# Reordering the first two products of FFN blocks 0 and 1 around the hand-over from output projection to feed-forward

A Trainium2 kernel in Tile, reviewed for correctness before it was run.

## The reference

~~~python
import jax, jax.numpy as jnp
from jax import lax
import numpy as np
D_MODEL = 1024
BATCH = 1
SEQ = 1024
DEPTH = 1
EXPAND = 2
D_MIX = EXPAND * D_MODEL
HEAD_DIM = 64
D_SSD = D_MIX // 2
D_SB = D_MIX - D_SSD
N_SSD_HEADS = D_SSD // HEAD_DIM
N_SB_HEADS = D_SB // HEAD_DIM
SSD_GROUPS = 2
SSD_STATE = 128
CONV_WIDTH = 4
D_CONV = D_SSD + 2 * SSD_GROUPS * SSD_STATE
SSD_CHUNK = 128
SB_BLOCK = 128
D_FF = -(-8 * D_MODEL // (3 * 256)) * 256
N_MOD = 6
EPS = 1e-6
IN_SPLITS = [int(s) for s in np.cumsum([D_SSD, D_CONV, N_SSD_HEADS, D_SB, D_SB])]
D_IN_PROJ = IN_SPLITS[-1] + D_SB
kernel_name = "hymba_ssd_stickbreaking_adaln_block"
def rms_norm(x, w):
    xf = x.astype(jnp.float32)
    y = xf * lax.rsqrt(jnp.mean(xf * xf, axis=-1, keepdims=True) + EPS)
    return (y * w.astype(jnp.float32)).astype(x.dtype)
def causal_depthwise_conv(u, w, b):
    out = lax.conv_general_dilated(
        u, w[:, None, :], window_strides=(1,), padding=[(CONV_WIDTH - 1, 0)],
        dimension_numbers=("NWC", "WIO", "NWC"), feature_group_count=u.shape[-1])
    return out + b
def ssd_chunked(x, dt, a, b_mat, c_mat):
    bsz, seq, n_heads, p = x.shape
    g, n = b_mat.shape[2], b_mat.shape[3]
    e = n_heads // g
    nc, t = seq // SSD_CHUNK, SSD_CHUNK
    xg = (x * dt[..., None]).reshape(bsz, nc, t, g, e, p)
    a_dt = jnp.moveaxis((a * dt).reshape(bsz, nc, t, g, e), 2, -1)
    a_cs = jnp.cumsum(a_dt, axis=-1)
    bm = b_mat.reshape(bsz, nc, t, g, n)
    cm = c_mat.reshape(bsz, nc, t, g, n)
    idx = jnp.arange(t)
    causal = idx[:, None] >= idx[None, :]
    seg = a_cs[..., :, None] - a_cs[..., None, :]
    decay = jnp.exp(jnp.where(causal, seg, -jnp.inf))
    scores = jnp.einsum("bclgn,bcsgn->bcgls", cm, bm)
    y_diag = jnp.einsum("bcgls,bcgels,bcsgep->bclgep", scores, decay, xg)
    decay_states = jnp.exp(a_cs[..., -1:] - a_cs)
    states = jnp.einsum("bclgn,bcgel,bclgep->bcgepn", bm, decay_states, xg)
    chunk_decay = jnp.exp(a_cs[..., -1])
    def step(carry, inp):
        st, dec = inp
        return carry * dec[..., None, None] + st, carry
    init = jnp.zeros_like(states[:, 0])
    _, prev_states = lax.scan(step, init, (jnp.moveaxis(states, 1, 0), jnp.moveaxis(chunk_decay, 1, 0)))
    prev_states = jnp.moveaxis(prev_states, 0, 1)
    y_off = jnp.einsum("bclgn,bcgepn,bcgel->bclgep", cm, prev_states, jnp.exp(a_cs))
    return (y_diag + y_off).reshape(bsz, seq, n_heads, p)
def ssd_mixer(z, xbc, dt_raw, conv_w, conv_b, dt_bias, a_log, d_skip, norm_w):
    bsz, seq, _ = z.shape
    f32 = jnp.float32
    xbc = jax.nn.silu(causal_depthwise_conv(xbc, conv_w, conv_b)).astype(f32)
    xs = xbc[..., :D_SSD]
    bm = xbc[..., D_SSD:D_SSD + SSD_GROUPS * SSD_STATE].reshape(bsz, seq, SSD_GROUPS, SSD_STATE)
    cm = xbc[..., D_SSD + SSD_GROUPS * SSD_STATE:].reshape(bsz, seq, SSD_GROUPS, SSD_STATE)
    xh = xs.reshape(bsz, seq, N_SSD_HEADS, HEAD_DIM)
    dt = jax.nn.softplus(dt_raw.astype(f32) + dt_bias.astype(f32))
    a = -jnp.exp(a_log.astype(f32))
    y = ssd_chunked(xh, dt, a, bm, cm) + d_skip.astype(f32)[:, None] * xh
    y = y.reshape(bsz, seq, D_SSD) * jax.nn.silu(z.astype(f32))
    yg = y.reshape(bsz, seq, SSD_GROUPS, D_SSD // SSD_GROUPS)
    yg = yg * lax.rsqrt(jnp.mean(yg * yg, axis=-1, keepdims=True) + EPS)
    return (yg.reshape(bsz, seq, D_SSD) * norm_w.astype(f32)).astype(z.dtype)
def stick_breaking_mixer(q, k, v, q_norm_w, k_norm_w):
    bsz, seq, _ = q.shape
    f32 = jnp.float32
    q = rms_norm(q.reshape(bsz, seq, N_SB_HEADS, HEAD_DIM), q_norm_w).astype(f32).transpose(0, 2, 1, 3)
    k = rms_norm(k.reshape(bsz, seq, N_SB_HEADS, HEAD_DIM), k_norm_w).astype(f32).transpose(0, 2, 1, 3)
    vh = v.reshape(bsz, seq, N_SB_HEADS, HEAD_DIM).astype(f32).transpose(0, 2, 1, 3)
    scale = HEAD_DIM ** -0.5
    outs = []
    for blk in range(seq // SB_BLOCK):
        start, end = blk * SB_BLOCK, (blk + 1) * SB_BLOCK
        qb, kp, vp = q[:, :, start:end], k[:, :, :end], vh[:, :, :end]
        logits = jnp.einsum("bhqd,bhkd->bhqk", qb, kp) * scale
        t_pos = start + jnp.arange(SB_BLOCK)
        s_pos = jnp.arange(end)
        strict = s_pos[None, :] < t_pos[:, None]
        log_rem = jnp.where(strict, jax.nn.log_sigmoid(-logits), 0.0)
        log_between = lax.cumsum(log_rem, axis=3, reverse=True) - log_rem
        weights = jnp.where(strict, jnp.exp(jax.nn.log_sigmoid(logits) + log_between), 0.0)
        outs.append(jnp.einsum("bhqk,bhkd->bhqd", weights, vp))
    o = jnp.concatenate(outs, axis=2)
    return o.transpose(0, 2, 1, 3).reshape(bsz, seq, D_SB).astype(v.dtype)
def setup_inputs(seed: int = 0) -> dict:
    key = jax.random.key(seed)
    ks = jax.random.split(key, 24)
    f32 = jnp.float32
    nrm = lambda k, shape, s: jax.random.normal(k, shape, f32) * s
    dt0 = jnp.exp(jax.random.uniform(ks[8], (DEPTH, N_SSD_HEADS), f32,
                                     float(np.log(1e-3)), float(np.log(1e-1))))
    dt_bias = dt0 + jnp.log(-jnp.expm1(-dt0))
    return {
        "x": nrm(ks[0], (BATCH, SEQ, D_MODEL), 1.0),
        "c": nrm(ks[1], (BATCH, D_MODEL), 1.0),
        "w_ada": nrm(ks[2], (DEPTH, D_MODEL, N_MOD * D_MODEL), 0.5 * D_MODEL ** -0.5),
        "b_ada": nrm(ks[3], (DEPTH, N_MOD * D_MODEL), 0.01),
        "norm1_w": 1.0 + nrm(ks[4], (DEPTH, D_MODEL), 0.02),
        "w_in": nrm(ks[5], (DEPTH, D_MODEL, D_IN_PROJ), D_MODEL ** -0.5),
        "conv_w": nrm(ks[6], (DEPTH, CONV_WIDTH, D_CONV), CONV_WIDTH ** -0.5),
        "conv_b": nrm(ks[7], (DEPTH, D_CONV), 0.01),
        "dt_bias": dt_bias,
        "a_log": jnp.log(jax.random.uniform(ks[9], (DEPTH, N_SSD_HEADS), f32, 1.0, 16.0)),
        "d_skip": 1.0 + nrm(ks[10], (DEPTH, N_SSD_HEADS), 0.02),
        "ssd_norm_w": 1.0 + nrm(ks[11], (DEPTH, D_SSD), 0.02),
        "q_norm_w": 1.0 + nrm(ks[12], (DEPTH, HEAD_DIM), 0.02),
        "k_norm_w": 1.0 + nrm(ks[13], (DEPTH, HEAD_DIM), 0.02),
        "w_out": nrm(ks[14], (DEPTH, D_MIX, D_MODEL), D_MIX ** -0.5),
        "norm2_w": 1.0 + nrm(ks[15], (DEPTH, D_MODEL), 0.02),
        "w_gate": nrm(ks[16], (DEPTH, D_MODEL, D_FF), D_MODEL ** -0.5),
        "w_up": nrm(ks[17], (DEPTH, D_MODEL, D_FF), D_MODEL ** -0.5),
        "w_down": nrm(ks[18], (DEPTH, D_FF, D_MODEL), D_FF ** -0.5),
    }
def reference(x, c, w_ada, b_ada, norm1_w, w_in, conv_w, conv_b, dt_bias, a_log, d_skip,
              ssd_norm_w, q_norm_w, k_norm_w, w_out, norm2_w, w_gate, w_up, w_down):
    cond = jax.nn.silu(c)
    for layer in range(DEPTH):
        mod = (cond @ w_ada[layer] + b_ada[layer])[:, None, :]
        sh1, sc1, g1, sh2, sc2, g2 = jnp.split(mod, N_MOD, axis=-1)
        h = rms_norm(x, norm1_w[layer]) * (1.0 + sc1) + sh1
        proj = h @ w_in[layer]
        z, xbc, dt_raw, q, k, v = jnp.split(proj, IN_SPLITS, axis=-1)
        y_ssd = ssd_mixer(z, xbc, dt_raw, conv_w[layer], conv_b[layer], dt_bias[layer],
                          a_log[layer], d_skip[layer], ssd_norm_w[layer])
        y_sb = stick_breaking_mixer(q, k, v, q_norm_w[layer], k_norm_w[layer])
        mix = jnp.concatenate([y_ssd, y_sb], axis=-1) @ w_out[layer]
        x = x + g1 * mix
        h = rms_norm(x, norm2_w[layer]) * (1.0 + sc2) + sh2
        ffn = (jax.nn.silu(h @ w_gate[layer]) * (h @ w_up[layer])) @ w_down[layer]
        x = x + g2 * ffn
    return x
_drawn_inputs = setup_inputs
def setup_inputs(seed=0):
    import zlib
    import numpy as np
    out = dict(_drawn_inputs(seed))
    spreads = {}
    factors = {'b_ada': 4.602,
     'norm1_w': 8.0,
     'conv_b': 47.218,
     'd_skip': 64.0,
     'ssd_norm_w': 24.376,
     'q_norm_w': 8.0,
     'k_norm_w': 8.0,
     'norm2_w': 8.0}
    for name, (base, spread) in spreads.items():
        noise = np.random.default_rng([zlib.crc32(name.encode()), seed]).standard_normal(out[name].shape)
        drawn = base * np.exp(spread * noise) if base else spread * noise
        out[name] = __import__('jax').numpy.asarray(drawn.astype(out[name].dtype))
    for name, factor in factors.items():
        out[name] = (out[name] * factor).astype(out[name].dtype)
    return out
~~~

## The kernel before

This version gave wrong values:

~~~text
output 0 (1, 1024, 1024): relative error 3.376e-01 (under 2e-2 is asked for); farthest at (0, 953, 2): 152.91513061523438 for 75.3446044921875
~~~

Parts that the change does not touch are left out, as marked.

~~~python
from contextlib import ExitStack
import concourse.bass as bass
import concourse.tile as tile
from concourse import mybir
from concourse.masks import make_identity
F32 = mybir.dt.float32
F32R = mybir.dt.float32r
I32 = mybir.dt.int32
AF = mybir.ActivationFunctionType
ALU = mybir.AluOpType
PSUM = bass.MemoryType.PSUM
DRAM = bass.MemoryType.DRAM
P = 128
S = 1024
D = 1024
KT = D // P
TB = S // P
H = 16
HD = 64
NG = 2
DFF = 2816
NFF = DFF // P
EPS = 1e-6
RSQRT_MAGIC = 1597463007.0
def build(tc, t, dbg=None, stop=None):
# ... lines 26 to 30 left out
    def after(inst, earlier):
        tc.add_manual_dep(inst.ins, earlier.ins.name,
# ... lines 33 to 57 left out
    const = st.enter_context(tc.tile_pool(name="const", bufs=1))
    dram = st.enter_context(tc.tile_pool(name="dram", bufs=1, space=DRAM))
    xbc_s = dram.tile([NG, 6, P, S], F32, name="xbc_s")
    g1_s = dram.tile([1, D], F32, name="g1_s")
    csT_s = dram.tile([P, P], F32, name="csT_s")
    yssd_s = dram.tile([TB, P, KT, P], F32, name="yssd_s")
    ysb_s = dram.tile([TB, 2, 2, HD, KT, P], F32, name="ysb_s")
    x1_s = dram.tile([TB, P, D], F32, name="x1_s")
    a_s = dram.tile([NFF, P, S], F32, name="a_s")
    ident = const.tile([P, P], F32, name="ident")
    make_identity(nc, ident)
    ones = const.tile([P, P], F32, name="ones")
    nc.gpsimd.memset(ones, 1.0)
    tri = const.tile([P, P], F32, name="tri")
    nc.gpsimd.affine_select(out=tri, in_=ones, compare_op=ALU.is_ge, fill=0.0, base=0,
                            pattern=[[1, P]], channel_multiplier=-1)
    sfx = const.tile([P, P], F32, name="sfx")
    nc.gpsimd.affine_select(out=sfx, in_=ones, compare_op=ALU.is_ge, fill=0.0, base=-1,
                            pattern=[[-1, P]], channel_multiplier=1)
    cols0 = const.tile([P, 80], F32, name="cols0")
    cols1 = const.tile([P, 62], F32, name="cols1")
# ... lines 79 to 82 left out
    cond = const.tile([P, KT], F32, name="cond")
    modT = const.tile([P, 16], F32, name="modT")
    sc2 = const.tile([P, KT], F32, name="sc2")
    yssq = const.tile([P, NG * TB], F32, name="yssq")
    sh2 = modT[:, 0:8]
    tiny = st.enter_context(tc.tile_pool(name="tiny", bufs=2))
    def rsqrt(n, src, scale, tag, eng=None):
        e = eng or nc.vector
        v = tiny.tile([P, max(n, 4)], F32, tag=tag + "v", name="rs_v")[:, 0:n]
        y = tiny.tile([P, max(n, 4)], F32, tag=tag + "y", name="rs_y")[:, 0:n]
        u = tiny.tile([P, max(n, 4)], F32, tag=tag + "u", name="rs_u")[:, 0:n]
# ... lines 94 to 106 left out
    def ada_acc(pool, j, acctag, accbufs, rawtag, rawbufs, gp=False):
        c0 = 2 * D + 512 * j
        acc = pool.tile([P, 512], F32, tag=acctag, bufs=accbufs, name="acc")
        for k in range(KT):
            raw = pool.tile([P, 512], F32, tag=rawtag, bufs=rawbufs, name="adaraw")
# ... lines 112 to 127 left out
    apool = st.enter_context(tc.tile_pool(name="apool", bufs=16))
    def page(name):
        return apool.tile([P, S], F32R, tag="page", name=name)
# ... lines 131 to 134 left out
    psz = ssd.enter_context(tc.tile_pool(name="psz", bufs=2, space=PSUM))
    pss = ssd.enter_context(tc.tile_pool(name="pss", bufs=2, space=PSUM))
    xwp = xw.enter_context(tc.tile_pool(name="xwp", bufs=3, side="right"))
    psx = xw.enter_context(tc.tile_pool(name="psx", bufs=2, space=PSUM, side="right"))
    xw_tiles = {}
    pcount = [0]
    def ps(name, tag=None):
        pcount[0] += 1
        return pss.tile([P, 512], F32, tag=tag or "ab"[pcount[0] & 1], name=name)
    def load_x_weights(g, b, compute=True):
        fb = [4 * g, 4 * g + 1, 4 * g + 2, 4 * g + 3, 8 + g, 10 + g][b]
        c0 = D + fb * P
        raw = xwp.tile([P, KT, P], F32, tag="xraw", bufs=2, name="xraw")
        hi = xwp.tile([P, KT, P], F32R, tag="xhi", name="xhi")
        lo = xwp.tile([P, KT, P], F32R, tag="xlo", name="xlo")
# ... lines 150 to 163 left out
    def x_block(g, b, res=None):
        if res is None:
            res = [psx.tile([P, 512], F32, tag="px", name="px") for half in range(2)]
# ... lines 167 to 170 left out
        u = xwp.tile([P, S + 3], F32, tag="xu", bufs=2, name="xu")
# ... lines 172 to 174 left out
        v = xwp.tile([P, S], F32, tag="xv", bufs=2, name="xv")
# ... lines 176 to 182 left out
    with tc.tile_pool(name="start", bufs=1) as sp:
        xt = [sp.tile([P, D], F32, name=f"xt{i}") for i in range(TB)]
# ... lines 185 to 187 left out
        def ada_load(j, k4):
            r = sp.tile([P, 4, 2, 256], F32, tag="ada_raw", bufs=5, name="ada_raw")
# ... lines 190 to 198 left out
        rows0 = sp.tile([80, P], F32, name="rows0")
# ... lines 200 to 214 left out
        rows1 = sp.tile([62, P], F32, name="rows1")
# ... lines 216 to 226 left out
        ssq = sp.tile([P, TB], F32, name="ssq")
        def norm(i0, engs, small=None):
            n = len(engs)
            for i in range(i0, i0 + n):
                junk = sp.tile([P, D], F32, tag="junk", name="junk")
# ... lines 232 to 240 left out
        def ada_sum(j):
            acc = sp.tile([P, 512], F32, tag="acc", bufs=2, name="acc")
# ... lines 243 to 250 left out
        def ada_cols0(j, acc):
# ... lines 252 to 254 left out
            shc[j] = sp.tile([P, 2], F32, tag="shc", bufs=4, name="shc")
            scc[j] = sp.tile([P, 2], F32, tag="scc", bufs=4, name="scc")
# ... lines 257 to 260 left out
        def turn_h(k, half):
# ... lines 262 to 265 left out
            hf = sp.tile([P, 512], F32, tag="hf", bufs=3, name="hf")
# ... lines 267 to 270 left out
        first = {4: [psx.tile([P, 512], F32, tag="px", name="px") for half in range(2)],
                 5: [psz.tile([P, 512], F32, tag="pz", name="px") for half in range(2)],
# ... lines 273 to 330 left out
    zp = ssd.enter_context(tc.tile_pool(name="zp", bufs=1))
    dtp = ssd.enter_context(tc.tile_pool(name="dtp", bufs=1))
    dtx = ExitStack()
    dtt = dtx.enter_context(tc.tile_pool(name="dtt", bufs=1))
    CH = TB * H
    dtw = dtt.tile([P, KT, H], F32, name="dtw")
    dma(out=dtw, in_=kview(w_in, 2560, H))
    dtw2 = dtt.tile([P, KT, 2 * H], F32R, name="dtw2")
    nc.scalar.copy(dtw2[:, :, 0:H], dtw)
    lo_of(dtw2[:, :, H:], dtw, dtw2[:, :, 0:H])
    dtu = dtt.tile([2 * H, S], F32, name="dtu")
# ... lines 342 to 348 left out
    sel = dtt.tile([2 * H, H], F32, name="sel")
# ... lines 350 to 353 left out
    bc16 = dtp.tile([P, 3, H], F32, name="bc16")
# ... lines 355 to 357 left out
    def pos_exp(out, x, n, tag):
        a = dtt.tile([P, n], F32, tag="pe_a", name="pe_a")
# ... lines 360 to 363 left out
    av = dtt.tile([P, H], F32, name="av")
    pos_exp(av, bc16[:, 1], H, "a")
    dtv = dtp.tile([P, CH], F32, name="dtv")
    dd = dtt.tile([P, CH], F32, name="dd")
# ... lines 368 to 370 left out
    ab = dtt.tile([P, CH], F32, name="ab")
    nc.vector.scalar_tensor_tensor(out=ab, in0=dd, scalar=-1.0, in1=dd, op0=ALU.mult, op1=ALU.min)
    ee = dtt.tile([P, CH], F32, name="ee")
    pos_exp(ee, ab, CH, "e")
    ts_ = dtt.tile([P, CH], F32, name="ts_")
# ... lines 376 to 378 left out
    s2 = dtt.tile([P, CH], F32, name="s2")
# ... lines 380 to 386 left out
    adt = dtt.tile([P, CH], F32, name="adt")
# ... lines 388 to 394 left out
    g1row = dtp.tile([1, D], F32, name="g1row")
# ... lines 396 to 403 left out
    STEPS = ((0, 4), (2,), (1,))
# ... lines 405 to 431 left out
    cs = dtp.tile([P, CH], F32, name="cs")
    nc.vector.tensor_copy(cs, pcs[:, 0:CH])
    ex3 = dtp.tile([P, 3 * CH], F32, name="ex3")
# ... lines 435 to 439 left out
    csT = dtt.tile([P, CH], F32, name="csT")
# ... lines 441 to 451 left out
    sq = ssd.enter_context(tc.tile_pool(name="sq", bufs=2, reuse_waits="tile"))
    def load_z_weights(g):
        res = []
        for k in range(KT):
            raw = zp.tile([P, 512], F32, tag="zraw", bufs=3, name="zraw")
            w = zp.tile([P, 2, 512], F32R, tag="zw", bufs=8, name="zw")
# ... lines 458 to 466 left out
    def ssd_front(g, c, prev):
        hc = slice(c * H + g * 8, c * H + g * 8 + 8)
        xc = sq.tile([P, 6, P], F32, tag="xc", bufs=2, name="xc")
        dma(out=xc, in_=xbc_s[g, :, :, c * P:(c + 1) * P].rearrange("b p t -> p b t"))
        BT, CT = xc[:, 4], xc[:, 5]
# ... lines 472 to 474 left out
        btok = sq.tile([P, P], F32, tag="btok", name="btok")
        nc.scalar.copy(btok, pt[:, 0:P])
        scT = sq.tile([P, P], F32, tag="scT", name="scT")
# ... lines 478 to 481 left out
        xdt = sq.tile([P, 512], F32, tag="xdt", name="xdt")
        nc.vector.tensor_tensor(out=h8(xdt), in0=h8(px), in1=hb(dtv[:, hc]), op=ALU.mult)
        yy = sq.tile([P, 512], F32, tag="yy", bufs=4, name="yy")
        nc.vector.tensor_tensor(out=h8(yy), in0=h8(px), in1=hb(dskip[:, g * 8:g * 8 + 8]), op=ALU.mult)
        if c + 1 < TB:
            xdd = sq.tile([P, 512], F32, tag="xdd", bufs=1, name="xdd")
            nc.vector.tensor_tensor(out=h8(xdd), in0=h8(xdt), in1=hb(edec[:, hc]), op=ALU.mult)
        if prev is not None:
            pyo = ps("pyo", "b")
            mm(pyo, CT, prev, True, True)
            yo = sq.tile([P, 512], F32, tag="yo", bufs=1, name="yo")
# ... lines 493 to 495 left out
        if c + 1 < TB:
            pst = ps("pst", "b")
            mm(pst, btok, xdd, True, True)
            new = sq.tile([P, 512], F32, tag="state", name="state")
# ... lines 500 to 512 left out
    def ssd_diag(g, c, scT, xdt, yy):
        pyd = ps("pyd", "b")
        for q in range(2):
            seg = sq.tile([P, 4, P], F32, tag="seg", bufs=3, name="seg")
# ... lines 517 to 528 left out
    def ssd_gate(g, c, zw, yy):
        tok = slice(c * P, (c + 1) * P)
        pz = psz.tile([P, 512], F32, tag="pz", name="pz")
        for k in range(KT):
            mm3(pz, hh[k][:, tok], hl[k][:, tok], zw[k][:, 0], zw[k][:, 1], k == 0, k == KT - 1)
        sz = sq.tile([P, 512], F32, tag="sz", bufs=2, name="sz")
# ... lines 535 to 540 left out
        yt = sq.tile([P, 4, P], F32, tag="yt", bufs=1, name="yt")
# ... lines 542 to 557 left out
    SC = 2
# ... lines 559 to 566 left out
    apw = aw.enter_context(tc.tile_pool(name="apw", bufs=9, side="right"))
    psp = aw.enter_context(tc.tile_pool(name="psp", bufs=2, side="right", space=PSUM))
    aw2 = ExitStack()
    apr = aw2.enter_context(tc.tile_pool(name="apr", bufs=1, side="right"))
    NP = H // 2
    SLOT0, CL, FL0, FL, FT0, LAG, LAGS, LAGQ, SHIFT, D0, E0, C0 = 150, 0.5, 0.0, 0.5, 0.2, 2, 0.1, 0.2, 0.0, 0.14, 0.0, -0.25
    A0T, A0D = 0.01, 0.14
    WD = -6
    WT = (7.18, 7.22, 7.26, 7.4, 7.7, 7.98, 7.99, 8.0)
    NQS = 4
    CA = 3 * P
    w_pages, kp_t, qs_t, v_t = {}, {}, {}, {}
    w_raw = {}
    def qkv_load(p, k):
        raw = w_raw[p, k] = apr.tile([P, 3, P], F32, tag="wraw", bufs=5, name="wraw")
# ... lines 582 to 586 left out
    def qkv_split(p, k):
        rf = w_raw[p, k].rearrange("p a c -> p (a c)")
        w = apw.tile([P, 2, 3 * P], F32R, tag="wp", bufs=9, name="wp")
# ... lines 590 to 612 left out
    def apool_(name, bufs=1, **kw):
        return at.enter_context(tc.tile_pool(name=name, bufs=bufs, reuse_waits="tile", **kw))
    pgq = st.enter_context(tc.tile_pool(name="pgq", bufs=4, reuse_waits="tile"))
# ... lines 616 to 620 left out
    def page_q(tag, name):
        return pgq.tile([P, S], F32R, tag=tag, name=name)
# ... lines 623 to 626 left out
    pr_tiles = [ap1.tile([P, S + 4], F32, name=f"pr{i}") for i in range(2)]
    for q in pr_tiles:
        nc.gpsimd.memset(q[:, S:S + 1], 0.0)
    idz = ap1.tile([P, S], F32, name="idz")
    nc.gpsimd.memset(idz[:, 0:S - P], 0.0)
    nc.gpsimd.tensor_copy(idz[:, S - P:], ident)
    def qkv_unit(p, u):
# ... lines 634 to 636 left out
        raw = apr.tile([P, 2, 384], F32, tag="qkraw", bufs=4, name="qkraw")
        vt = apv.tile([P, 2, 2, P], F32R, tag="vt", bufs=8, name="vt")
# ... lines 639 to 641 left out
        def project(t2, k):
            if k == 0:
                pps[t2] = psp.tile([P, 512], F32, tag="pp", name="pp")
# ... lines 645 to 669 left out
        sqv = apr.tile([P, 2, 4, HD], F32, tag="sqv", bufs=1, name="sqv")
        nc.scalar.activation(sqv.rearrange("p t a d -> p t (a d)"), raw[:, :, 0:256], AF.Square)
        red = tiny.tile([P, 8], F32, tag="qkred", name="qkred")
# ... lines 673 to 682 left out
        pq = psq.tile([P, 512], F32, tag="pq", name="pq")
# ... lines 684 to 706 left out
    class Step:
# ... lines 708 to 710 left out
        def logits(self, m):
# ... lines 712 to 714 left out
            if m == 0 or self.parts[m - 1][0] != qb:
                self.be = ap2.tile([P, S], F32, tag="be", bufs=4, name="be")
# ... lines 717 to 720 left out
            pl = psl.tile([P, 512], F32, tag="pl", name="pl")
# ... lines 722 to 731 left out
        def turn(self, jp):
            i, ws = self.i, self.ws
            pt = pst_.tile([P, 512], F32, tag="pt", name="ptw")
# ... lines 735 to 742 left out
            wh = ap2.tile([P, 512], F32R, tag="wth", bufs=3, name="wth")
            wl = ap2.tile([P, 512], F32R, tag="wtl", bufs=3, name="wtl")
# ... lines 745 to 747 left out
        def sums(self, jp):
            p, i, hd = self.p, self.i, self.hd
            if jp == 0:
                self.pa = psa.tile([P, 512], F32, tag="pa", name="pa")
# ... lines 752 to 761 left out
            if jp == i:
                yt = ap2.tile([P, 2, P], F32, tag="yth", bufs=2, name="yth")
# ... lines 764 to 815 left out
    def a0_load(i):
        if not y_pages:
            y_pages.extend(page("y_page").rearrange("p (k c) -> p k c", c=P) for _ in range(8))
            x1_pages.extend(apool.tile([P, D], F32, tag="page", name="x1") for _ in range(TB))
# ... lines 820 to 825 left out
    def a0_block(i):
# ... lines 827 to 829 left out
        for g in range(NG):
            po = psp.tile([P, 512], F32, tag="pp", name="poa")[:, 0:CA]
# ... lines 832 to 855 left out
    NA = (D - CA) // 2
    wa, wa_pool = {}, []
    def wa_weight(k):
        w = page_q("kp" if k < 2 or k > 5 else "qs", "wa")
        raw = wa_pool[0].tile([P, 2, NA], F32, tag="waraw", name="waraw")
        dma(out=raw, in_=w_out[k * P:(k + 1) * P, CA:].rearrange("p (a c) -> p a c", a=2))
        last = y_pages[(0, 3, 6)[k // 3]].rearrange("p k c -> p (k c)")[:, k % 3 * NA:k % 3 * NA + NA]
        hi2 = w[:, 0:2 * NA].rearrange("p (a c) -> p a c", a=2)
        def split(ct=None):
            if ct is None:
                nc.scalar.activation(hi2, raw, AF.Copy, scale=ssdnT[:, k:k + 1])
                ct = 0
            hi, lo = hi2[:, ct], (w[:, 2 * NA:3 * NA], last)[ct]
            nc.vector.scalar_tensor_tensor(out=lo, in0=raw[:, ct], scalar=ssdnT[:, k:k + 1],
                                           in1=f32(hi), op0=ALU.mult, op1=ALU.subtract)
            wa[ct, k] = hi, lo
        return split
    yr = rsqrt(NG * TB, yssq, 1.0 / 512, "yn", nc.gpsimd)
    atoms = []
    for p in range(NP):
        atoms += attention_atoms(p, p == NP - 1)
        for u in range(4):
            atoms += unit_atoms(p, u)
    atoms += a0_atoms()
    atoms.sort(key=lambda a: a[0])
    end = 1 + max(n for n, a in enumerate(atoms) if a[2:] == ("unit",))
    for a in atoms[:end]:
        chain["on"] = a[0] >= C0
        a[1]()
    aw2.close()
    oww = ExitStack()
    wa_pool.append(oww.enter_context(tc.tile_pool(name="owp", bufs=8, side="right", reuse_waits="tile")))
    rest, splits = atoms[end:], {}
    for k in range(KT):
        rest.append((WT[k], lambda k=k: splits.update({k: wa_weight(k)})))
        rest.append((WT[k] + 0.06, lambda k=k: splits[k]()))
    rest.sort(key=lambda a: a[0])
    for a in rest:
        a[1]()
    for k in range(KT):
        splits[k](1)
    chain["on"] = False
    oww.close()
    aw.close()
    ou = ExitStack()
    op1 = ou.enter_context(tc.tile_pool(name="op1", bufs=2, side="right", reuse_waits="tile"))
    pso = ou.enter_context(tc.tile_pool(name="pso", bufs=2, side="right", space=PSUM))
    if "ysb" in dbg:
        dma(out=dbg["ysb"], in_=ysb_s)
    if stop == "ysb":
        at.close(); ou.close(); st.close(); return
    def y_tiles():
        raw = op1.tile([P, KT, P], F32, tag="yraw", bufs=2, name="yraw")
        hi = op1.tile([P, KT, P], F32R, tag="yhi", name="yhi")
        lo = op1.tile([P, KT, P], F32R, tag="ylo", name="ylo")
        return raw, hi, lo
    def y_ssd(i):
        raw, hi, lo = y_tiles()
        y_hl[i] = hi, lo
        def split():
            dma(out=raw, in_=yssd_s[i])
            nc.scalar.copy(hi, raw)
            lo_of(lo, raw, hi)
        return split
    split0 = y_ssd(0)
    xt_t = {}
    def x_load(i):
        xt_t[i] = op1.tile([P, D], F32, tag="xt", bufs=2, name="xt2")
        dma(out=xt_t[i], in_=x_d[i * P:(i + 1) * P, :])
    g1b = op1.tile([P, D], F32, tag="g1b", bufs=1, name="g1b")
    def out_weights(k, c0, hi, lo):
        raw = op1.tile([P, 512], F32, tag="oraw", bufs=3, name="oraw")
        dma(out=raw, in_=w_out[D + k * P:D + (k + 1) * P, c0:c0 + 512])
        nc.vector.tensor_tensor(out=raw, in0=raw, in1=g1b[:, c0:c0 + 512], op=ALU.mult)
        nc.scalar.copy(hi, raw)
        lo_of(lo, raw, hi)
        return hi, lo
    def out_mm(hi, lo, w, ct, n, ks=range(KT)):
        po = (pso if n == 512 else psg).tile([P, 512], F32, tag="po" if n == 512 else "gu", name="po")[:, 0:n]
        for k in ks:
            mm3(po, hi[:, k], lo[:, k], *w[ct, k], k == ks[0], k == ks[-1])
        return po
    at.close()
    psr = st.enter_context(tc.tile_pool(name="psr", bufs=2, space=PSUM, reuse_waits="tile"))
    psg = st.enter_context(tc.tile_pool(name="psg", bufs=4, space=PSUM, reuse_waits="tile"))
    ou2 = ExitStack()
    opp = ou2.enter_context(tc.tile_pool(name="opp", bufs=1))
    wb = {}
    def out_a(m, i):
        for ct in range(2):
            xo = x1[i][:, CA + ct * NA:CA + ct * NA + NA]
            for g in range(NG):
                po = out_mm(*y_hl[i], wa, ct, NA, range(4 * g, 4 * g + 4))
                if g == 0:
                    nc.scalar.activation(xo, po, AF.Copy, scale=yr[:, i:i + 1])
                else:
                    nc.vector.scalar_tensor_tensor(out=xo, in0=po, scalar=yr[:, TB + i:TB + i + 1], in1=xo,
                                                   op0=ALU.mult, op1=ALU.add)
        nc.gpsimd.tensor_tensor(out=x1[i], in0=x1[i], in1=g1b, op=ALU.mult)
        for n in (2 * m, 2 * m + 1):
            ct, k = n // KT, n % KT
            k = k ^ 4 if ct == 0 else k
            early = ct == 0 and k < 4
            w = opp.tile([P, S], F32R, tag="wb0" if early else "wb", bufs=4 if early else 12, name="wb")
            wb[ct, k] = out_weights(k, ct * 512, w[:, 0:512], w[:, 512:])
    def x_add(i):
        nc.gpsimd.tensor_tensor(out=x1[i], in0=x1[i], in1=xt_t[i], op=ALU.add)
    def y_load(i, eng=nc.gpsimd):
        raw, hi, lo = y_tiles()
        rb = op1.tile([P, KT, P], F32, tag="yraw", bufs=2, name="rb")
        for hd in range(2):
            dma(out=raw[hd * HD:hd * HD + HD], in_=ysb_s[i, hd, 0])
            dma(out=rb[hd * HD:hd * HD + HD], in_=ysb_s[i, hd, 1])
        eng.tensor_tensor(out=raw, in0=raw, in1=rb, op=ALU.add)
        nc.scalar.copy(hi, raw)
        lo_of(lo, raw, hi)
        return hi, lo
    blocks = (7, 6, 0, 1, 2, 3, 4, 5)
    dma(out=g1b, in_=g1_s.broadcast_to([P, D]))
    split0()
    for m, i in enumerate(blocks):
        if 1 <= m < 6:
            y_ssd(m)()
        if m == TB - 1:
            y_hl[0] = y_load(0, nc.vector)
        out_a(m, i)
        x_load(i)
        x_add(i)
    hf2 = [[page_q(tag, "hf2").bitcast(F32) for k in range(KT // 2)] for tag in ("kp", "qs")]
    chain["on"], chain["last"] = True, None
    right = {}
    def right_op(name, make):
        right[name] = [[make(name + "h") for _ in range(2)], [make(name + "l") for _ in range(2)]]
    right_op("B11", page)
    right_op("B21", page)
    def b_norm(i):
        h = op1.tile([P, D], F32, tag="xt", bufs=2, name="hn")
        ssq = tiny.tile([P, 2], F32, tag="n2ssq", name="n2ssq")
        for ct in range(2):
            cs_ = slice(ct * 512, ct * 512 + 512)
            po = out_mm(*y_hl[i], wb, ct, 512)
            xo = x1[i][:, cs_]
            nc.vector.tensor_tensor(out=xo, in0=xo, in1=po, op=ALU.add)
            nc.scalar.activation(h[:, cs_], xo, AF.Square, accum_out=ssq[:, ct:ct + 1])
            if i == TB - 1 and ct == 0:
                for f in range(2):
                    gate_weights0(f)
        nc.vector.tensor_tensor(out=ssq[:, 0:1], in0=ssq[:, 0:1], in1=ssq[:, 1:2], op=ALU.add)
        r = rsqrt(1, ssq[:, 0:1], 1.0 / D, "n2")
        nc.scalar.activation(h[:, 0:512], x1[i][:, 0:512], AF.Copy, scale=r)
        nc.vector.tensor_scalar(out=h[:, 512:], in0=x1[i][:, 512:], scalar1=r, scalar2=None, op0=ALU.mult)
        dma(out=x1_s[i], in_=x1[i])
        return h
    def b_turn(i, h):
        o = i % 4 * P
        half = i // 4
        v = lambda t_: t_.rearrange("p (a c) -> p a c", a=2)[:, :, o:o + P]
        for k4 in range(0, KT, 4):
            pt = psr.tile([P, 512], F32, tag="pr", name="pt2")
            for k in range(k4, k4 + 4):
                tr(pt[:, (k - k4) * P:(k - k4 + 1) * P], h[:, k * P:(k + 1) * P])
            for k in range(k4, k4 + 4):
                nc.scalar.activation(hf2[half][k // 2][:, k % 2 * 512 + o:k % 2 * 512 + o + P],
                                     pt[:, (k - k4) * P:(k - k4 + 1) * P], AF.Identity,
                                     scale=sc2[:, k:k + 1], bias=sh2[:, k:k + 1])
            if half == 0:
                hi, lo = right["B11" if k4 == 0 else "B21"]
                for q in range(2):
                    src = v(hf2[0][k4 // 2 + q])
                    nc.vector.tensor_copy(v(hi[q]), src)
                    lo_of(v(lo[q]), src, v(hi[q]))
    gw0 = {}
    def gate_weights0(f):
        raw = op1.tile([P, KT, P], F32, tag="yraw", bufs=2, name="graw0")
        dma(out=raw, in_=kview(w_gate, f * P, P))
        hi, lo = (opp.tile([P, S], F32R, tag="wb0", bufs=4, name="gw0").rearrange("p (k c) -> p k c", k=KT)
                  for _ in range(2))
        nc.scalar.copy(hi, raw)
        lo_of(lo, raw, hi)
        for n, name in enumerate(("A11", "A12")):
            gw0[f, name] = hi[:, 4 * n:4 * n + 4], lo[:, 4 * n:4 * n + 4]
    MADE = {"M1": ("A11", "B11"), "M6": ("S2", "T2"), "M2": ("A12", "B21"), "M5": ("S1", "T1"),
            "M7": ("S3", "T3"), "M3": ("S4", "B22"), "M4": ("A22", "T4")}
    BANK = {"M1": "Z", "M2": "Z", "M6": "X", "M7": "X", "M4": "X", "M5": "Y", "M3": "Y"}
    OPENS = ("M1", "M6", "M5")
    left, banks, post = {}, {}, {}
    def product(f, m):
        a, b = MADE[m]
        bank = BANK[m]
        if m in OPENS:
            banks[f, bank] = psg.tile([P, 512], F32, tag="gu", name="p" + bank)
        hi, lo = left[f, a]
        bh, bl = right[b]
        for k in range(4):
            s = slice(k % 2 * 512, k % 2 * 512 + 512)
            mm3(banks[f, bank], hi[:, k], lo[:, k], bh[k // 2][:, s], bl[k // 2][:, s],
                m in OPENS and k == 0, k == 3, True)
    h = None
    for i in range(TB):
        if i + 1 < TB:
            y_hl[i + 1] = y_load(i + 1)
        hn = b_norm(i)
        if i:
            b_turn(i - 1, h)
        h = hn
    left.update(gw0)
    for m in ("M1", "M2"):
        for f in range(2):
            product(f, m)
    b_turn(TB - 1, h)
    ou2.close()
    ou.close()
    ff2 = ExitStack()
    psd = ff2.enter_context(tc.tile_pool(name="psd", bufs=2, space=PSUM, side="right"))
    fp2 = ff2.enter_context(tc.tile_pool(name="fp2", bufs=2, reuse_waits="tile"))
    def page_n(name):
        return fp2.tile([P, S], F32R, tag="np", bufs=12, name=name)
    def small(tag, bufs, name):
        return fp2.tile([P, 512], F32, tag=tag, bufs=bufs, name=name)
    raws = {}
    def weights_load(f, names=("A11", "A21", "A22", "A12")):
        for name in names:
            w, k4 = (w_gate if name[1] == "1" else w_up), 4 * (name[2] == "2")
            raw = raws[f, name] = fp2.tile([P, 4, P], F32, tag="raw", bufs=8, name="raw")
            dma(out=raw, in_=kview(w, f * P, P)[:, k4:k4 + 4])
    wcount = [0]
    def split_left(f, name, src, make):
        w = make("wl").rearrange("p (h k c) -> p h k c", h=2, k=4)
        nc.scalar.copy(w[:, 0], src)
        lo_of(w[:, 1], src, w[:, 0])
        left[f, name] = w[:, 0], w[:, 1]
    def page_w(name):
        wcount[0] += 1
        return page_q("kp" if wcount[0] & 1 else "qs", name)
    def weight_steps(f):
        raw = lambda n: raws[f, n]
        s = {}
        def combine(name, a, b, op):
            s[name] = fp2.tile([P, 4, P], F32, tag="s", bufs=4, name="s")
            nc.vector.tensor_tensor(out=s[name], in0=a, in1=b, op=op)
        def whole(name):
            if (f, name) not in left:
                split_left(f, name, raw(name), page_w)
        def s12():
            combine("S1", raw("A21"), raw("A22"), ALU.add)
            combine("S2", s["S1"], raw("A11"), ALU.subtract)
        def s34():
            combine("S3", raw("A11"), raw("A21"), ALU.subtract)
            combine("S4", raw("A12"), s["S2"], ALU.subtract)
        return [lambda: whole("A11"), s12, lambda: split_left(f, "S2", s["S2"], page_w), lambda: whole("A12"),
                lambda: split_left(f, "S1", s["S1"], page_w), s34, lambda: split_left(f, "S3", s["S3"], page_w),
                lambda: split_left(f, "S4", s["S4"], page_w), lambda: whole("A22")]
    def finish(f, m):
        z, x, y = (banks.get((f, n)) for n in "ZXY")
        add = lambda out, a, b: nc.vector.tensor_tensor(out=out, in0=a, in1=b, op=ALU.add)
        if m == "M1":
            post[f, "t"] = small("t", 4, "t1")
            nc.scalar.copy(post[f, "t"], z)
        elif m == "M2":
            post[f, "g"] = small("g", 4, "sg")
            nc.scalar.activation(post[f, "g"], z, AF.Silu)
        elif m == "M6":
            post[f, "p"] = small("p", 2, "sp")
            add(post[f, "p"], post[f, "t"], x)
        elif m == "M5":
            post[f, "q"] = small("q", 3, "sq_")
            add(post[f, "q"], post[f, "t"], y)
        elif m == "M7":
            add(post[f, "q"], post[f, "q"], x)
        elif m == "M3":
            add(post[f, "p"], post[f, "p"], y)
            nc.scalar.activation(post[f, "p"], post[f, "p"], AF.Silu)
        else:
            t_, g, p_, q = (post.pop((f, n)) for n in "tgpq")
            add(t_, t_, x)
            nc.vector.tensor_tensor(out=g, in0=g, in1=t_, op=ALU.mult)
            nc.vector.tensor_tensor(out=q, in0=q, in1=p_, op=ALU.mult)
            dma(out=a_s[f, :, 0:512], in_=g)
            dma(out=a_s[f, :, 512:], in_=q)
    for f in range(2):
        for m in ("M1", "M2"):
            finish(f, m)
    weights_load(2, ("A11", "A12"))
    for name in ("A11", "A12"):
        split_left(2, name, raws[2, name], page_n)
    weights_load(0)
    product(2, "M1")
    tmp3 = [page_n("t3").bitcast(F32) for _ in range(2)]
    for name, make in (("T2", page), ("T1", page), ("T3", page_n), ("T4", page_n)):
        right_op(name, make)
    for q in range(2):
        b11, b21, b12, b22 = hf2[0][q], hf2[0][2 + q], hf2[1][q], hf2[1][2 + q]
        tt = lambda out, a, b, op: nc.vector.tensor_tensor(out=out, in0=a, in1=b, op=op)
        tt(tmp3[q], b22, b12, ALU.subtract)
        tt(b12, b12, b11, ALU.subtract)
        tt(b11, tmp3[q], b11, ALU.add)
        nc.scalar.copy(right["T2"][0][q], b11)
        lo_of(right["T2"][1][q], b11, right["T2"][0][q])
    finish(2, "M1")
    product(2, "M2")
    steps0 = weight_steps(0)
    for st_ in steps0[1:3]:
        st_()
    right_op("B22", page_n)
    def right_split(name, srcs):
        for q in range(2):
            nc.scalar.copy(right[name][0][q], srcs[q])
            lo_of(right[name][1][q], srcs[q], right[name][0][q])
    right_split("T1", hf2[1][0:2])
    steps0[4]()
    right_split("T3", tmp3)
    steps0[5]()
    steps0[6]()
    finish(2, "M2")
    right_split("B22", hf2[1][2:4])
    for q in range(2):
        nc.vector.tensor_tensor(out=hf2[0][2 + q], in0=hf2[0][2 + q], in1=hf2[0][q], op=ALU.subtract)
    right_split("T4", hf2[0][2:4])
    steps0[7]()
    steps0[8]()
    g2b = fp2.tile([P, D], F32, bufs=1, name="g2b")
    dma(out=g2b, in_=t["b_ada"][:, 5 * D:6 * D].broadcast_to([P, D]))
    weights_load(1)
    ORDER = ("M1", "M6", "M2", "M5", "M7", "M3", "M4")
    late = []
    for f in range(NFF):
        ahead = []
        if f + 1 < NFF:
            ahead = weight_steps(f + 1)
            if f + 2 < NFF:
                ahead.insert(6, lambda f=f: weights_load(f + 2))
        order = [m for m in ORDER if f > 2 or m not in ("M1", "M2")]
        for n, m in enumerate(order):
            product(f, m)
            for a in ahead[n * len(ahead) // len(order):(n + 1) * len(ahead) // len(order)]:
                a()
            while late:
                finish(*late.pop(0))
            late.append((f, m))
        if f in (8, 10):
            accs[f] = ada_acc(fp2, 6 + (f - 8) // 2, "acc", 1, "adaraw", 2)
        if f in (9, 11):
            ada_rows(accs[f - 1], g2b, (f - 9) // 2, psd.tile([P, 512], F32, tag="po", name="pc3"))
    def down_load(ct, f):
        raw = page_q("qs", "araw").bitcast(F32)
        dma(out=raw, in_=a_s[f])
        wr = fp2.tile([P, 512], F32, tag="raw", bufs=8, name="draw")
        dma(out=wr, in_=w_down[f * P:(f + 1) * P, ct * 512:ct * 512 + 512])
        return raw, wr
    def down_split(raw, wr):
        ah, al = page("ah"), page("al")
        w = page_q("kp", "dw").rearrange("p (h c) -> p h c", h=2)
        nc.scalar.copy(w[:, 0], wr)
        lo_of(w[:, 1], wr, w[:, 0])
        nc.scalar.copy(ah, raw)
        lo_of(al, raw, ah)
        return ah, al, w
    def down_out(ct, i, po):
        cs_ = slice(ct * 512, ct * 512 + 512)
        xr = small("t", 4, "xr")
        dma(out=xr, in_=x1_s[i][:, cs_])
        y = small("g", 4, "yo")
        nc.vector.tensor_tensor(out=y, in0=po, in1=g2b[:, cs_], op=ALU.mult)
        nc.vector.tensor_tensor(out=y, in0=y, in1=xr, op=ALU.add)
        dma(out=t["out"][0, i * P:(i + 1) * P, cs_], in_=y)
    todo = [(ct, f) for ct in range(2) for f in range(NFF)]
    loaded = {n: down_load(*todo[n]) for n in range(2)}
    made = {0: down_split(*loaded[0])}
    while late:
        finish(*late.pop(0))
    made[1] = down_split(*loaded[1])
    po = None
    for n, (ct, f) in enumerate(todo):
        if n + 2 < len(todo):
            loaded[n + 2] = down_load(*todo[n + 2])
        if f == 0:
            prev, po = po, []
        ah, al, w = made.pop(n)
        xr = []
        for i in range(TB):
            if f == 0:
                if prev:
                    down_out(0, i, prev[i])
                pool, tag = ((psg, "gu"), (psd, "po"), (psr, "pr"))[0 if i < 4 else 1 if i < 6 else 2]
                po.append(pool.tile([P, 512], F32, tag=tag, name="pdn"))
            c = slice(i * P, i * P + P)
            mm3(po[i], ah[:, c], al[:, c], w[:, 0], w[:, 1], f == 0, f == NFF - 1)
            if n + 1 == len(todo):
                down_out(1, i, po[i])
        if n + 2 < len(todo):
            made[n + 2] = down_split(*loaded[n + 2])
    chain["on"] = False
    ff2.close()
    st.close()
_INS = ["x", "c", "w_ada", "b_ada", "norm1_w", "w_in", "conv_w", "conv_b", "dt_bias", "a_log", "d_skip",
        "ssd_norm_w", "q_norm_w", "k_norm_w", "w_out", "norm2_w", "w_gate", "w_up", "w_down"]
def kernel(**inputs):
    import numpy as np
    import concourse.bacc as bacc
    from concourse.bass_utils import run_bass_kernel_spmd
    nc = bacc.Bacc("TRN2", target_bir_lowering=False, num_devices=1)
    arrays, t = {}, {}
    for name in _INS:
        a = np.ascontiguousarray(inputs[name])
        arrays[f"in_{name}_dram"] = a
        t[name] = nc.dram_tensor(f"in_{name}_dram", a.shape, mybir.dt.from_np(a.dtype), kind="ExternalInput").ap()
    t["out"] = nc.dram_tensor("out_0_dram", (1, S, D), F32, kind="ExternalOutput").ap()
    with tile.TileContext(nc) as tc:
        build(tc, t)
    r = run_bass_kernel_spmd(nc, [arrays], core_ids=[0])
    return r.results[0]["out_0_dram"]
~~~

## The change

The feed-forward uses a seven-product Strassen–Winograd scheme in which M1 and M2 share PSUM bank Z. The plain M1 must be copied out as `t1` before M2 accumulates onto it. For blocks 0 and 1 the change issues only M1 before the last `b_turn`, copies it out once the feed-forward pools exist, and then adds M2. The SiLU of M1+M2 is moved behind the T2 build, so the scalar engine can prepare right-hand operands while the tensor engine runs M2.

~~~diff
--- before.py
+++ after.py
@@ -1058,11 +1058,10 @@
         if i:
             b_turn(i - 1, h)
         h = hn
     left.update(gw0)
-    for m in ("M1", "M2"):
-        for f in range(2):
-            product(f, m)
+    for f in range(2):
+        product(f, "M1")
     b_turn(TB - 1, h)
     ou2.close()
     ou.close()
     ff2 = ExitStack()
@@ -1132,10 +1131,11 @@
             nc.vector.tensor_tensor(out=q, in0=q, in1=p_, op=ALU.mult)
             dma(out=a_s[f, :, 0:512], in_=g)
             dma(out=a_s[f, :, 512:], in_=q)
     for f in range(2):
-        for m in ("M1", "M2"):
-            finish(f, m)
+        finish(f, "M1")
+    for f in range(2):
+        product(f, "M2")
     weights_load(2, ("A11", "A12"))
     for name in ("A11", "A12"):
         split_left(2, name, raws[2, name], page_n)
     weights_load(0)
@@ -1150,8 +1150,10 @@
         tt(b12, b12, b11, ALU.subtract)
         tt(b11, tmp3[q], b11, ALU.add)
         nc.scalar.copy(right["T2"][0][q], b11)
         lo_of(right["T2"][1][q], b11, right["T2"][0][q])
+    for f in range(2):
+        finish(f, "M2")
     finish(2, "M1")
     product(2, "M2")
     steps0 = weight_steps(0)
     for st_ in steps0[1:3]:
~~~

## The check

The check is the build for the chip, then a run in the instruction-level simulator with its race detector on. The run must end, and the outputs must be finite and agree with the reference within bounds. The ways it can end:

A. it passes
B. a data race: two accesses to the same memory (SBUF, PSUM or DRAM) that nothing orders, a PSUM bank conflict among them
C. a semaphore race: a wait that different increments can meet, or an increment or clear that is not ordered with a wait and can change what the wait sees
D. deadlock or hang: instructions wait on each other for ever, whether the build finds the cycle, the simulator stops, or the run times out
E. NaN or inf turns up in an output or on the way
F. wrong values: finite, but they differ from the reference by more than the check allows
G. a read of memory that was never written or still holds another tile's data, or an access out of bounds
H. the build refuses the kernel: no space, an operand or instruction that the hardware rules do not allow, or a check of the builder such as low-precision accumulation
I. the chip stops the program with an error

## The review, before the run

**The old fault.** Previously `finish(f, "M1")` was traced after `product(f, "M2")`, so `post[f, "t"]` held M1+M2 for f = 0 and 1. That spoils C21, C12 and C22 in 2 of 22 blocks. A rough variance estimate gives about 0.3 relative error, larger for tokens 512 and up. This fits 0.3376 with the farthest point at row 953, so no second numeric fault is needed to explain it.

**Algebra after the change.**
- t = M1 and g = silu(M1+M2).
- p = t+M6, later + (M5+M3), which is C12.
- q = t+M5, later + (M6+M7), which is C22.
- t + (M6+M7+M4) is C21, with T4 = B21−T2.
- For f = 0 and 1 the order is now product M1, finish M1, product M2, finish M2. Safe.

**Bank Z and its written bits.** M1 opens with `m in OPENS and k == 0`; M2 carries no opening flag and adds. The Trainium skill's PSUM page says the bits stay set until another opening matmul hits that bank, and that a synchronised mid-group read is allowed. Blocks f > 2 already use this pattern. The scalar copy and the following M2 touch the same PSUM tile, so the framework orders them. Safe.

**PSUM slots.** `psg` has 4 "gu" slots: Z0, Z1, Z2, then X0. Y0 needs Z0 back, and `finish(0, "M2")` is traced before `product(0, "M6")`. X1 takes Z1's slot in the same way. No cycle.

**Small tiles.** "t" has 4 buffers and holds t0, t1, t2 until `finish(0, "M4")`. "g" has 4 and holds three. Safe.

**Right operands.** M2 reads `right["B21"]`, made by `page` from `apool`, which lives to the end. It is complete after `b_turn(3)`. Nothing writes these pages between the old and new places of M2. T2 and T4 change `hf2`, not the B21 pages.

**Left operands: the place of least trust.** M2 reads `left[f, "A12"]`, which comes from `left.update(gw0)`. `gate_weights0` allocates those tiles with `opp.tile([P, S], F32R, tag="wb0", bufs=4, ...)`, and `opp` was entered on `ou2`. The old code issued M2 before `ou2.close()`. The new code runs `ou2.close()`, opens `fp2`, and only then calls `product(f, "M2")`. All four gw0 tiles (hi and lo for f = 0, 1) are therefore read after their pool has closed. Block 2 is not exposed, because its A12 is split into `page_n`.

Elsewhere the kernel keeps to pool lifetimes: `aw2.close()` waits for the last unit atom, and `oww.close()` follows the last `splits[k](1)`. Nothing in the change moves gw0 to a longer-lived pool.

**If the builder tolerates late use.** Assume tags are laid out in first-use order. `opp` then has wb at 0–48 KB and wb0 at 48–64 KB. `fp2` starts at the same base with t at 0–8, raw at 8–24 and np at 24–72 KB. The early writes are t, raw, and np slots 0–3 (24–40 KB), and they miss gw0. np slots 6–9 cover it and are first written by later right-operand splits.

With `reuse_waits="tile"` and releases that count every accessor, those writes wait for M2 and the result is right. If the hand-over were per pool, t would wait for gw0's release, gw0 for M2, and M2 for the copy into t. That is a deadlock found at build. If late readers were not counted, the order would rest on the scalar queue running `finish(f, "M2")` before the T3 copies.

**Other checks.** Shapes and dtypes of M2's operands are unchanged. `weight_steps(1)` skips "A11" and "A12" because they are in `left`; that only tests the key. `steps0` skips indices 0 and 3. No manual semaphores are involved.

The arithmetic is repaired, but reading tiles of a closed pool is closed off by no line of code. A builder lifetime check is the likeliest first failure. Tolerance of the late read is the main alternative.

A 33%, B 4%, C 0%, D 12%, E 1%, F 3%, G 5%, H 42%, I 0%

Forecast: H.

## The result

The version deadlocked.

~~~text
DeadlockException: Deadlock detected!
  line 1265, in kernel: with tile.TileContext(nc) as tc:
~~~

## The repair

A later version passed the same check. Against the failing version:

~~~diff
--- before.py
+++ after.py
@@ -1035,38 +1035,40 @@
         for n, name in enumerate(("A11", "A12")):
             gw0[f, name] = hi[:, 4 * n:4 * n + 4], lo[:, 4 * n:4 * n + 4]
     MADE = {"M1": ("A11", "B11"), "M6": ("S2", "T2"), "M2": ("A12", "B21"), "M5": ("S1", "T1"),
             "M7": ("S3", "T3"), "M3": ("S4", "B22"), "M4": ("A22", "T4")}
     BANK = {"M1": "Z", "M2": "Z", "M6": "X", "M7": "X", "M4": "X", "M5": "Y", "M3": "Y"}
     OPENS = ("M1", "M6", "M5")
     left, banks, post = {}, {}, {}
     def product(f, m):
         a, b = MADE[m]
-        bank = BANK[m]
-        if m in OPENS:
+        apart = m == "M2" and f < 2
+        bank = "W" if apart else BANK[m]
+        if m in OPENS or apart:
             banks[f, bank] = psg.tile([P, 512], F32, tag="gu", name="p" + bank)
         hi, lo = left[f, a]
         bh, bl = right[b]
         for k in range(4):
             s = slice(k % 2 * 512, k % 2 * 512 + 512)
             mm3(banks[f, bank], hi[:, k], lo[:, k], bh[k // 2][:, s], bl[k // 2][:, s],
-                m in OPENS and k == 0, k == 3, True)
+                (m in OPENS or apart) and k == 0, k == 3, True)
     h = None
     for i in range(TB):
         if i + 1 < TB:
             y_hl[i + 1] = y_load(i + 1)
         hn = b_norm(i)
         if i:
             b_turn(i - 1, h)
         h = hn
     left.update(gw0)
     for f in range(2):
-        product(f, "M1")
+        for m in ("M1", "M2"):
+            product(f, m)
     b_turn(TB - 1, h)
     ou2.close()
     ou.close()
     ff2 = ExitStack()
     psd = ff2.enter_context(tc.tile_pool(name="psd", bufs=2, space=PSUM, side="right"))
     fp2 = ff2.enter_context(tc.tile_pool(name="fp2", bufs=2, reuse_waits="tile"))
     def page_n(name):
         return fp2.tile([P, S], F32R, tag="np", bufs=12, name=name)
     def small(tag, bufs, name):
@@ -1105,20 +1107,22 @@
                 lambda: split_left(f, "S1", s["S1"], page_w), s34, lambda: split_left(f, "S3", s["S3"], page_w),
                 lambda: split_left(f, "S4", s["S4"], page_w), lambda: whole("A22")]
     def finish(f, m):
         z, x, y = (banks.get((f, n)) for n in "ZXY")
         add = lambda out, a, b: nc.vector.tensor_tensor(out=out, in0=a, in1=b, op=ALU.add)
         if m == "M1":
             post[f, "t"] = small("t", 4, "t1")
             nc.scalar.copy(post[f, "t"], z)
         elif m == "M2":
-            post[f, "g"] = small("g", 4, "sg")
-            nc.scalar.activation(post[f, "g"], z, AF.Silu)
+            g = post[f, "g"] = small("g", 4, "sg")
+            if f < 2:
+                add(g, post[f, "t"], banks[f, "W"])
+            nc.scalar.activation(g, g if f < 2 else z, AF.Silu)
         elif m == "M6":
             post[f, "p"] = small("p", 2, "sp")
             add(post[f, "p"], post[f, "t"], x)
         elif m == "M5":
             post[f, "q"] = small("q", 3, "sq_")
             add(post[f, "q"], post[f, "t"], y)
         elif m == "M7":
             add(post[f, "q"], post[f, "q"], x)
         elif m == "M3":
@@ -1126,39 +1130,36 @@
             nc.scalar.activation(post[f, "p"], post[f, "p"], AF.Silu)
         else:
             t_, g, p_, q = (post.pop((f, n)) for n in "tgpq")
             add(t_, t_, x)
             nc.vector.tensor_tensor(out=g, in0=g, in1=t_, op=ALU.mult)
             nc.vector.tensor_tensor(out=q, in0=q, in1=p_, op=ALU.mult)
             dma(out=a_s[f, :, 0:512], in_=g)
             dma(out=a_s[f, :, 512:], in_=q)
     for f in range(2):
-        finish(f, "M1")
-    for f in range(2):
-        product(f, "M2")
+        for m in ("M1", "M2"):
+            finish(f, m)
     weights_load(2, ("A11", "A12"))
     for name in ("A11", "A12"):
         split_left(2, name, raws[2, name], page_n)
     weights_load(0)
     product(2, "M1")
     tmp3 = [page_n("t3").bitcast(F32) for _ in range(2)]
     for name, make in (("T2", page), ("T1", page), ("T3", page_n), ("T4", page_n)):
         right_op(name, make)
     for q in range(2):
         b11, b21, b12, b22 = hf2[0][q], hf2[0][2 + q], hf2[1][q], hf2[1][2 + q]
         tt = lambda out, a, b, op: nc.vector.tensor_tensor(out=out, in0=a, in1=b, op=op)
         tt(tmp3[q], b22, b12, ALU.subtract)
         tt(b12, b12, b11, ALU.subtract)
         tt(b11, tmp3[q], b11, ALU.add)
         nc.scalar.copy(right["T2"][0][q], b11)
         lo_of(right["T2"][1][q], b11, right["T2"][0][q])
-    for f in range(2):
-        finish(f, "M2")
     finish(2, "M1")
     product(2, "M2")
     steps0 = weight_steps(0)
     for st_ in steps0[1:3]:
         st_()
     right_op("B22", page_n)
     def right_split(name, srcs):
         for q in range(2):
             nc.scalar.copy(right[name][0][q], srcs[q])
~~~

## Which parts matter

Each of these was run through the same check:

- only the part of the repair at lines 1044 to 1045 (from `bank = BANK[m]`) of the failing version: read memory that it had not written, or went out of bounds ("RuntimeError: Attempt to read data for psum tensor pW_12111 (id: 760) accessed memory that's potentially conflicting with /   - po_11155 (line 934, ")
- only the part of the repair at lines 1063 to 1063 (from `product(f, "M1")`) of the failing version: deadlocked, as before
- only the part of the repair at lines 1135 to 1137 (from `finish(f, "M1")`) of the failing version: gave wrong values ("output 0 (1, 1024, 1024): relative error 1.332e-01 (under 2e-2 is asked for); farthest at (0, 398, 694): -0.2789492607116699 for 35.42082214355469")
- the repair without its part at lines 1052 to 1052 (from `m in OPENS and k == 0, k == 3, True)`) of the failing version: read memory that it had not written, or went out of bounds ("RuntimeError: Attempt to read data for psum tensor pW_12067 (id: 757) accessed memory that's potentially conflicting with /   - po_11141 (line 934, ")
- the repair without its part at lines 1114 to 1115 (from `post[f, "g"] = small("g", 4, "sg")`) of the failing version: gave wrong values ("output 0 (1, 1024, 1024): relative error 1.332e-01 (under 2e-2 is asked for); farthest at (0, 398, 694): -0.2789492607116699 for 35.42082214355469")
- the repair without its part at lines 1154 to 1155 (from `for f in range(2):`) of the failing version: passed the check

## Why

**The lines.** The change took `product(f, "M2")` for blocks 0 and 1 from before `ou2.close()` to after the opening of `fp2`. It also put it after `finish(f, "M1")`.

In code order:
1. In the last `b_norm`, `gate_weights0` fills the `wb0` tiles of `opp`. They become `left[f, "A11"]` and `left[f, "A12"]`.
2. `product(f, "M1")` opens bank Z.
3. `ou2.close()` ends `opp`.
4. `fp2` is opened on the same side.
5. `finish(f, "M1")` runs `nc.scalar.copy(post[f, "t"], z)`. Its target is a fresh `fp2` tile.
6. `product(f, "M2")` reads the `wb0` tiles and accumulates onto Z.

**The cycle.** The copy in step 5 is the waiter. Its first write to `t` needs `fp2` memory, which must first be given back by `opp`. A tile is released only after all its accessors, and M2 in step 6, later in code, is now the last reader of the gw0 tiles.

M2 writes the bank that the copy reads, so it must follow the copy. The copy waits for `opp`, `opp` waits for M2, and M2 waits for the copy. The exception is raised at `with tile.TileContext(nc) as tc`, so the build finds it.

**The runs of parts.** Two runs each broke the cycle, the first by cutting one edge and the second by dropping the late M2 altogether, and both got past the deadlock.
- Lines 1044–1045 alone give M2 a bank W of its own, while M2 stays after the close. The build finished, and the simulator then refused a read of `pW`, because W was never opened. So the late read of a closed pool's tile is not itself refused by the build. The deadlock also needs the shared bank.
- Lines 1135–1137 alone drop the late M2 and keep the early `t` copies. No deadlock followed, but the error was 1.332e-01, because M2 was then never issued for these blocks.
- Line 1063 alone adds an early M2 but leaves the late one. It deadlocked as before.

**The repair.** Lines 1063 and 1135–1137 put the only M2 of these blocks back before the close and before the copy, so it no longer waits for the copy. Lines 1044–1045 give it bank W, so the copy takes M1 alone. This is a cure: the edge from M2 to the copy is gone, and with it the cycle.

The remaining lines serve the numbers. Moving M2 back with the shared bank would restore the old version, in which `t1` held M1+M2 (3.376e-01). Line 1052 opens W; without it the read of `pW` is refused. Lines 1114–1115 add `t` and W before the SiLU; without them the SiLU takes M1 alone, again 1.332e-01.

Lines 1154–1155 have nothing to do with the fault: the repair passed without removing them, since a second `finish(f, "M2")` only recomputes `g`.

A smaller repair might leave M2 late, with an opened bank W and the added sum. Not run.

**Not settled.** The exception names no instructions. Whether `t` overlaps a gw0 tile by address, or waits for the whole of `opp`, is not shown. Nor is the part that `reuse_waits="tile"` plays.

## On a chip

The kernel was never built, so nothing reaches a chip. If the same waits were written by hand, the scalar and tensor engines would wait for each other for ever; the Trainium skill's "Debugging Trainium Hangs" page lists an unsatisfiable set of dependencies as a cause of hangs.

## The review in hindsight

The review named the cause but chose another letter. It found the moved read of gw0, and for the case of a hand-over per pool it wrote the cycle out: "t would wait for gw0's release, gw0 for M2, and M2 for the copy into t. That is a deadlock found at build." It then gave D 12% and H 42%.

Two steps went wrong. "A builder lifetime check is the likeliest first failure" supposed a check that no line of the kernel shows. The run of lines 1044–1045 alone built with the same late read, so closing the pool was no refusal.

The other step is "Assume tags are laid out in first-use order", followed by "they miss gw0". Joined to a hand-over per tile, this guessed address map cut the edge between `t` and `opp`, and with it the deadlock; which of the two guesses failed is not shown.

The code gave enough to rank D first. `fp2` is the next SBUF pool opened after `ou2.close()`, on the same side as `opp`. The copy into `fp2` stands before M2 in code and must also precede it through bank Z. Two of the three edges were certain; the third rested on layout and on how memory is handed over.

The explanation of the old error and the repaired algebra were sound, as were the checks of the PSUM slots.

## What to carry to other kernels

When work is moved past the close of a pool, list which of its operands live in that pool and which writes into the successor pool the moved work must wait for. If one such write comes earlier in code, the old pool waits for the moved work and the moved work waits for the new pool: a cycle wherever that write has to wait for memory of the old pool. A shared accumulation bank is such a wait, so giving the later product its own bank, with its own opening matmul, removes that wait; the two results must then be added afterwards. Do not let a guessed address layout cut an edge of a cycle that is otherwise complete.
